# A change to a kernel

A Trainium2 kernel in Tile for eight cores. Each change is traced through the code before it is run; then its result is given, and at the end why.

## The inputs

From the reference program:

~~~python
D_MODEL = 1024
BATCH = 1
SEQ = 256
DEPTH = 2
N_A_LAYERS = DEPTH // 2
N_B_LAYERS = DEPTH - N_A_LAYERS
RMS_EPS = 1e-6
GATED_NORM_EPS = 1e-5
SSM_EXPAND = 2
SSM_D_INNER = SSM_EXPAND * D_MODEL
SSM_HEAD_DIM = 64
SSM_N_HEADS = SSM_D_INNER // SSM_HEAD_DIM
SSM_N_GROUPS = 8
SSM_D_STATE = 128
SSM_CONV = 4
SSM_CHUNK = 128
SSM_CONV_DIM = SSM_D_INNER + 2 * SSM_N_GROUPS * SSM_D_STATE
SSM_IN_DIM = SSM_D_INNER + SSM_CONV_DIM + SSM_N_HEADS
ATT_PATTERNS = ((128, 1), (512, 4), (2048, 16))
ATT_N_GROUPS = len(ATT_PATTERNS)
ATT_HEAD_DIM = 128
ATT_HEADS_PER_GROUP = 8
ATT_KV_HEADS_PER_GROUP = 2
ATT_Q_DIM = ATT_N_GROUPS * ATT_HEADS_PER_GROUP * ATT_HEAD_DIM
ATT_KV_DIM = ATT_N_GROUPS * ATT_KV_HEADS_PER_GROUP * ATT_HEAD_DIM
ATT_OUT_DIM = ATT_HEADS_PER_GROUP * ATT_HEAD_DIM
ROPE_DIM = ATT_HEAD_DIM // 4
ROPE_THETA = 500000.0
FFN_DIM = 2816
FFN_CONV = 3
kernel_name = 'yoco_mamba2_dilated_attn_hybrid'
~~~

The reference program's inputs, by name, type and shape, before any split over the cores:

~~~text
x: bfloat16 [1, 256, 1024]
a_norm: bfloat16 [1, 1024]
ssm_w_in: bfloat16 [1, 1024, 6176]
ssm_conv_w: bfloat16 [1, 4, 4096]
ssm_conv_b: bfloat16 [1, 4096]
ssm_dt_bias: bfloat16 [1, 32]
ssm_a_log: bfloat16 [1, 32]
ssm_d: bfloat16 [1, 32]
ssm_norm: bfloat16 [1, 2048]
ssm_w_out: bfloat16 [1, 2048, 1024]
kv_norm: bfloat16 [1024]
w_kv: bfloat16 [1024, 1536]
b_norm: bfloat16 [1, 1024]
att_w_q: bfloat16 [1, 1024, 3072]
att_w_o: bfloat16 [1, 1024, 1024]
ffn_norm: bfloat16 [2, 1024]
ffn_w_up: bfloat16 [2, 1024, 5632]
ffn_conv_w: bfloat16 [2, 3, 5632]
ffn_w_down: bfloat16 [2, 2816, 1024]
final_norm: bfloat16 [1024]
~~~

## The kernel

This version passes the check below. Parts that the changes do not touch are left out, as marked.

~~~python
import numpy as np
import ml_dtypes
import concourse.bass as bass
import concourse.tile as tile
from concourse import mybir
BF = mybir.dt.bfloat16
F32 = mybir.dt.float32
F16 = mybir.dt.float16
U16 = mybir.dt.uint16
AF = mybir.ActivationFunctionType
ALU = mybir.AluOpType
ENG = mybir.EngineType
# ... lines 13 to 17 left out
D = 1024
T = 256
FF = 2816
FC = 352
NEG = -1.0e30
SCALE = 128.0 ** -0.5
NJ = (128, 128, 96)
def input_shard_spec():
    return {
        "ssm_norm": (None, S8),
# ... lines 28 to 32 left out
        "ffn_w_down": (None, None, S8),
        "final_norm": (S8,),
    }
def _consts():
    p = np.arange(128)[:, None]
    f = np.arange(128)[None, :]
    neg = lambda ok: np.where(ok, 0.0, NEG)
    causal = f <= p
    upper = f >= p
    m4 = (p - f) % 4 == 0
    m16 = (p - f) % 16 == 0
    early = np.concatenate([(p == f), (p <= f), (p > f), neg(upper)], axis=1).astype(ml_dtypes.bfloat16)
    rt = np.zeros((128, 128))
    for i in range(16):
        rt[i + 16, i] = -1.0
        rt[i, i + 16] = 1.0
    late = np.concatenate(
        [neg(causal), neg(causal & m4), neg(causal & m16), neg(upper), neg(upper & m4), neg(upper & m16),
         neg(upper), neg(m4), neg(m16), neg(causal), neg(m4), neg(m16), rt],
        1,
    ).astype(ml_dtypes.bfloat16)
    inv = np.power(np.float32(500000.0), -np.arange(0, 32, 2, dtype=np.float32) / 32)
    ang = np.arange(T, dtype=np.float32)[None, :] * inv[:, None]
    cos = np.ones((128, T), np.float32)
    sin = np.zeros((128, T), np.float32)
    cos[0:16] = np.cos(ang)
    cos[16:32] = np.cos(ang)
    sin[0:16] = np.sin(ang)
    sin[16:32] = np.sin(ang)
    trig = np.concatenate([cos, sin], 1)
    flat = np.concatenate([np.ones((128, T)), np.zeros((128, T))], 1)
    trigs = np.stack([trig] * 6 + [flat] * 2).astype(np.float16)
    sel = np.zeros((8, 128, 256), np.float32)
    for c in range(8):
        sel[c, :, (c // 4) * 128 : (c // 4) * 128 + 128] = np.eye(128)
    return early, late, trigs, sel.astype(np.float16)
def kernel(tc, ins, outs):
    from contextlib import ExitStack
    nc = tc.nc
    with ExitStack() as es:
        P = es.enter_context(tc.sbuf_pool(name="main", bufs=1))
        PS = es.enter_context(tc.psum_pool(name="ps", bufs=1))
        es.enter_context(tc.manual_schedule(engines={ENG.PE, ENG.Activation, ENG.DVE, ENG.Pool, ENG.SP}))
        _body(tc, nc, P, PS, ins, outs[0])
def _body(tc, nc, P, PS, ins, out):
    V, A, G, PE, SP = nc.vector, nc.scalar, nc.gpsimd, nc.tensor, nc.sync
    def sb(name, shape, dt=BF, **kw):
        return P.tile(shape, dt, name=name, **kw)
    def bank(name, shape, dt=F32, tag="mm"):
        return PS.tile(shape, dt, name=name, tag=tag, bufs={"mm": 4, "cv": 2, "sm": 2}[tag])
    def mm(o, l, r, s, e):
        PE.matmul(o, l, r, start=s, stop=e, skip_group_check=True)
    early_np, late_np, trig_np, sel_np = _consts()
    early_d = nc.inline_tensor(early_np, name="c_early")
    late_d = nc.inline_tensor(late_np, name="c_late")
    trig_d = nc.inline_tensor(trig_np, name="c_trig")
    sel_d = nc.inline_tensor(sel_np, name="c_sel")
    x_in = ins["x"]
    w_in = ins["ssm_w_in"]
    pid = SP.partition_id()
    pidg = G.partition_id()
    yall = [sb(f"yall{h}", [128, 8, 2, 128], F16) for h in range(2)]
    xal = {n: [sb(f"xal{n}{h}", [128, 8, 128], F16) for h in range(2)] for n in "abc"}
    hal = {i: [[sb(f"ha{i}{h}{j}", [NJ[j], 8, 128], F16) for j in range(3)] for h in range(2)] for i in range(2)}
    kval = [sb(f"kval{h}", [128, 8, 192], F16) for h in range(2)]
    oal = [sb(f"oal{h}", [128, 8, 128], F16) for h in range(2)]
    pal = [sb(f"pal{h}", [128, 8, 130], U16) for h in range(2)]
    recv = yall + [t for n in "abc" for t in xal[n]] + [t for i in range(2) for h in range(2) for t in hal[i][h]]
    recv += kval + oal + pal
    xt = sb("xt", [128, 2, D], tag="big0")
    ce = sb("ce", [128, 4, 128])
    A.dma_start(out=ce[:], in_=early_d[:].rearrange("p (a b) -> p a b", b=128))
    for t in range(2):
        SP.dma_start(out=xt[:, t, :], in_=x_in[0, t * 128 : t * 128 + 128, :])
    rowa = sb("rowa", [8, 128])
    G.dma_start(out=rowa[:], in_=ins["a_norm"][0, :].rearrange("(a b) -> a b", b=128))
    A.preload_act_table_set(LNEXP)
    def wcols(name, col, n, k=8):
        t = sb(name, [128, k, n], tag=name)
        SP.dma_start(
# ... lines 113 to 178 stand in the diff
    ones = sb("ones", [128, T])
    V.memset(ones[:], 1.0)
    u = sb("u", [128, 4, 3 + T], F16)
    V.memset(u[:, :, 0:3], 0.0)
    uf = [sb(f"uf{j}", [NJ[j], 2, 2 + T], F16) for j in range(3)]
    for j in range(3):
        V.memset(uf[j][:, :, 0:2], 0.0)
    identh = sb("identh", [128, 128], F16)
    V.tensor_copy(identh[:], ident)
# ... lines 188 to 194 stand in the diff
    warm.i = 0
    eps6 = sb("eps6", [128, 1], F32)
    eps5 = sb("eps5", [128, 1], F32)
    V.memset(eps6[:], 1e-6)
    V.memset(eps5[:], 1e-5)
    lns = [sb(f"lns{i}", [128, 129], F32) for i in range(2)]
    def rsq(dst, src, eps, scale=1.0):
        lns.reverse()
# ... lines 203 to 244 stand in the diff
    ea = sb("ea", [128, 4], F32)
    A.activation(ea[:], h12[:, 1, :], AF.Exp)
    A.preload_act_table_set(EXPS)
    dt = sb("dt", [128, 2, 4], F32)
# ... lines 249 to 305 stand in the diff
            mm(fl, ident, uneg[:, None, :].broadcast_to([128, 4, 128]), False, False)
# ... lines 307 to 336 stand in the diff
    M = sb("M", [128, 2, 4, 128], F16)
    cbm = sb("cbm", [128, 2, 128], F16)
    st = sb("st", [128, 256], F16)
    CE = sb("CE", [128, 4, 128], F16)
    yg = sb("yg", [128, 2, T], F32)
    ysq = sb("ysq", [128, 2, T])
    yr = sb("yr", [128, T], F32)
    wn = sb("wn", [128, 2], F32)
    V.tensor_scalar(wn[:], vt[:, 16:18], 0.5, None, ALU.mult)
    ysend = sb("ysend", [128, 2, 2, 128], F16)
    h4 = lambda ap: ap.rearrange("p (h q) -> p h q", q=64)
    def xpose(c):
        xp = bank(f"xp{c}", [128, 256], F16, tag="cv")
        for j in range(2):
            PE.transpose(xp[:, j * 128 : j * 128 + 128], act[:, j, c * 128 : c * 128 + 128], identh[:])
# ... lines 352 to 358 stand in the diff
    for c in range(2):
# ... lines 360 to 370 stand in the diff
        yp[c] = bank(f"yp{c}", [128, 2, 128])
        for j in range(2):
            mm(yp[c][:, j, :], dD[:, j, :], act[:, j, c * 128 : c * 128 + 128], True, False)
            for hh in range(2):
                h = 2 * j + hh
                o = yp[c][hh * 64 : hh * 64 + 64, j, :]
                mm(o, xd[:, c, h * 64 : h * 64 + 64], M[:, c, h, :], False, c == 0)
                if c == 1:
                    mm(o, st[:, h * 64 : h * 64 + 64], CE[:, h, :], False, True)
    def ygate(c):
        s = slice(c * 128, c * 128 + 128)
        V.tensor_tensor(yg[:, :, s], yp[c][:], zs[:, :, s], ALU.mult)
        A.activation(ysq[:, :, s], yg[:, :, s], AF.Square)
        ys_ps = bank(f"ys{c}", [128, 128], tag="sm")
        for j in range(2):
            mm(ys_ps[:], onesD[:], ysq[:, j, s], j == 0, j == 1)
        return ys_ps
    def yout(c, ys_ps):
        s = slice(c * 128, c * 128 + 128)
        rsq(yr[:, s], ys_ps[:], eps5)
        for j in range(2):
            V.scalar_tensor_tensor(ysend[:, c, j, :], yg[:, j, s], wn[:, j : j + 1], yr[:, s], ALU.mult, ALU.mult)
    sems = {}
    def send(key, dst, src, pat):
        sem = cc.sems[len(sems)]
# ... lines 396 to 418 stand in the diff
    ymm(0)
    st_ps = bank("st_ps", [128, 256], tag="cv")
    mm(st_ps[:], Bt[:], xds[:], True, True)
    ys0 = ygate(0)
    A.activation(st[:], st_ps[:], AF.Copy, scale=0.125)
    V.tensor_tensor(CE[:], ebc[:], act[:, 3, None, 128:256].broadcast_to([128, 4, 128]), ALU.mult)
    V.tensor_tensor(M[:, 1], dk[:, 1], cbm[:, 1, None, :].broadcast_to([128, 4, 128]), ALU.mult)
    yout(0, ys0)
# ... lines 427 to 453 stand in the diff
    trigq = sb("trigq", [128, 2, T], F16, tag="wC")
    trigk = sb("trigk", [128, 2, T], F16)
    sel = sb("sel", [128, 2, 128], F16)
    wo = sb("wo", [128, 8, 128], tag="wz")
    fnw = sb("fnw", [128, 128])
    def resid(h, ps, res, tag, sc=1.0):
        xs = sb(f"xs_{tag}{h}", [128, 128], F16)
        V.scalar_tensor_tensor(xs[:], ps[:], sc, res[h][:], ALU.mult, ALU.add)
        send(f"x{tag}{h}", xal[tag][h][:], xs[:], "R p t -> S p R t")
        new = sb(f"res_{tag}{h}", [128, 128], F32)
        V.scalar_tensor_tensor(new[:], ps[:], sc, res[h][:], ALU.mult, ALU.add)
        res[h] = new
        return xs
    def outproj(h):
        op = bank(f"op{h}", [128, 128])
        for k in range(16):
            mm(op[:], w_out[:, k, :], yall[h][:, k // 2, k % 2, :], k == 0, k == 15)
        return resid(h, op, res, "a")
    def squares(x, tag):
        sq = sb(f"sq_{tag}", [128, 8, 128], tag="sq", bufs=2)
        A.activation(sq[:, 0:3], x[:, 0:3], AF.Square)
        V.tensor_tensor(sq[:, 3:8], x[:, 3:8], x[:, 3:8], ALU.mult)
        return sq
    def row_rms(sq, tag):
        ss = bank(f"ss_{tag}", [128, 128], tag="sm")
        for k in range(8):
            mm(ss[:], onesD[:], sq[:, k, :], k == 0, k == 7)
        r = sb(f"r_{tag}", [128, 128], F32)
        rsq(r[:], ss[:], eps6)
        return r
    class Ffn:
        def __init__(self, i, h, x):
            self.i, self.h, self.x = i, h, x
            self.t = f"f{i}{h}"
            self.ps, self.cp = {}, {}
            self.w = wup[i].bitcast(F16)
        def sq(self):
            self.s = squares(self.x, self.t)
        def rms(self):
            self.r = row_rms(self.s, self.t)
        def up(self, j):
            n = NJ[j]
# ... lines 496 to 502 stand in the diff
            V.tensor_tensor(
                uf[j][:, :, o : o + 128], self.ps[j][:n], self.r[:n, None, :].broadcast_to([n, 2, 128]), ALU.mult
            )
        def cv(self, j):
            n = NJ[j]
            o = self.h * 128
            cp = bank(f"fc{self.t}{j}", [128, 2, 128], tag="cv")
            for g in range(2):
                for t in range(3):
                    mm(cp[:n, g], dgu[self.i][j][:, g, t, :], uf[j][:, g, o + t : o + t + 128], t == 0, t == 2)
            sg = sb(f"sg{self.t}{j}", [n, 128], F16, tag=f"sg{j // 2}", bufs=2)
            hs = sb(f"hs{self.t}{j}", [n, 128], F16)
            A.activation(sg[:], cp[:n, 0], AF.Silu)
            V.scalar_tensor_tensor(hs[:], cp[:n, 1], 1.0 / 16, sg[:], ALU.mult, ALU.mult)
            send(f"h{self.t}{j}", hal[self.i][self.h][j][:], hs[:], "R p t -> S p R t")
            return hs
    def ffn_pair(i, x, late=None):
        a, b = Ffn(i, 0, x[0]), Ffn(i, 1, x[1])
        a.sq()
        a.up(0)
        a.rms()
        a.evac(0)
        a.up(1)
        a.evac(1)
        a.up(2)
        b.sq()
        a.evac(2)
# ... lines 530 to 544 stand in the diff
        if late:
            late(last)
    def down(i, h):
        dn = bank(f"dn{i}{h}", [128, 128])
        n = 0
        for j in range(3):
            for r in range(8):
                w = wd[i][:, r, j, :] if j < 2 else wd2[i][:, r, :]
                mm(dn[:], w, hal[i][h][j][:, r, :], n == 0, n == 23)
                n += 1
# ... lines 555 to 598 stand in the diff
    def att_kv(h):
        s = slice(h * 128, h * 128 + 128)
        sq = squares(xb[h], f"at{h}")
        kp = bank(f"kp{h}", [128, 192])
        for k in range(8):
            mm(kp[:, 0:128], wkv[:, k, 0:128].bitcast(F16), xb[h][:, k, :], k == 0, k == 7)
        for k in range(8):
            mm(kp[:, 128:192], xb[h][:, k, :], wkv[:, k, 128:192].bitcast(F16), k == 0, k == 7)
        ss = bank(f"ss_at{h}", [128, 129], tag="sm")
        for k in range(8):
            mm(ss[:, 0:128], onesD[:], sq[:, k, :], k == 0, k == 7)
        for k in range(8):
            mm(ss[:, 128:129], sq[:, k, :], onesD[:, 0:1], k == 0, k == 7)
        r = sb(f"r_at{h}", [128, 129], F32)
        rsq(r[:], ss[:], eps6)
        rb = r[:, None, 0:128].broadcast_to([128, 2, 128])
        rck = sb(f"rck{h}", [128, 2, 128], F32)
        rcq = sb(f"rcq{h}", [128, 2, 128], F32)
        V.tensor_tensor(rck[:], trigk[:, :, s], rb, ALU.mult)
        tk = sb(f"tk{h}", [128, 2, 128], F16)
        V.tensor_tensor(tk[:], kp[:, None, 0:128].broadcast_to([128, 2, 128]), rck[:], ALU.mult)
        A.activation(k_own[:, h, 128:192], kp[:, 128:192], AF.Copy, scale=r[:, 128:129])
        V.tensor_tensor(rcq[:], trigq[:, :, s], rb, ALU.mult)
        rk[h] = (tk, rcq)
    def att_kv2(h):
        tk, rcq = rk[h]
        ro = bank(f"rok{h}", [128, 128], tag="cv")
        mm(ro[:], ident, tk[:, 0, :], True, False)
        mm(ro[:], rt, tk[:, 1, :], False, True)
        A.activation(k_own[:, h, 0:128], ro[:], AF.Copy)
        send(f"k{h}", kval[h][:], k_own[:, h, :], "R p t -> S p R t")
    def att_q(h):
        tk, rcq = rk[h]
        qp = bank(f"qp{h}", [128, 3, 128])
        for g in range(3):
            for k in range(8):
                mm(qp[:, g, :], wq[:, k, g, :].bitcast(F16), xb[h][:, k, :], k == 0, k == 7)
        tq = sb(f"tq{h}", [128, 2, 3, 128], F16)
        for i in range(2):
            V.tensor_tensor(tq[:, i], qp[:], rcq[:, i, None, :].broadcast_to([128, 3, 128]), ALU.mult)
        st_[h] = tq
    def att_q2(h):
        tq = st_[h]
        ro = bank(f"roq{h}", [128, 3, 128], tag="cv")
        mm(ro[:], ident, tq[:, 0], True, False)
        mm(ro[:], rt, tq[:, 1], False, True)
# ... lines 645 to 663 stand in the diff
    mx = sb("mx", [128, 4], F32)
    pT = [sb(f"pT{i}", [128, 3, 128], F16) for i in range(3)]
    dgm = sb("dgm", [128, 2, 128])
    def mask_diag(ps, tr):
        mm(flat(ps[:]), ident, flat(cl[:, 3:6, :] if tr else cl[:, 0:3, :]), True, False)
    def mask_off(ps, tr):
        mm(flat(ps[:]), ident, flat(cl[:, 9:12, :] if tr else cl[:, 6:9, :]), True, False)
    def scores(name, hq, hk, tr, tag):
        ps = bank(name, [128, 3, 128], tag=tag)
        (mask_diag if hq == hk else mask_off)(ps, tr)
        for g in range(3):
            a, b = qT[:, hq, g, :], kT[:, hk, g, :]
            mm(ps[:, g, :], b if tr else a, a if tr else b, False, True)
        return ps
    def maxdiag(h, cols, ncol):
        m = mx[:, cols : cols + 1]
        if ncol == 2:
            V.tensor_tensor(m, m, mx[:, cols + 1 : cols + 2], ALU.max)
        V.tensor_scalar(dgm[:, h, :], ident, m, -1.0, ALU.mult, ALU.mult)
    def sub_exp(ps, h, dst):
        mm(flat(ps[:]), ones[:, 0:128], dgm[:, h, None, :].broadcast_to([128, 3, 128]), False, True)
        A.activation(dst[:], ps[:], AF.Exp)
# ... lines 686 to 745 stand in the diff
    for t in range(2):
        PE.transpose(rt_ps[:, t, :], res[t][:], identf[:])
    rtk = sb("rtk", [128, 2, 128], F32)
    V.tensor_copy(rtk[:], rt_ps[:])
    xf = sb("xf", [128, 2, 128], F32)
    pay = sb("pay", [128, 2, 130], U16)
    junk = sb("junk", [128, 128])
    fr = sb("fr", [128, 2], F32)
    fss = sb("fss", [128, 2], F32)
    ob = sb("ob", [128, 2, 8, 128])
    def fin(t):
        fp = bank(f"fin{t}", [128, 128])
        n = 0
        for j in range(3):
            for r_ in range(8):
                w = wd[1][:, r_, j, :] if j < 2 else wd2[1][:, r_, :]
                mm(fp[:], hal[1][t][j][:, r_, :], w, n == 0, n == 23)
                n += 1
        V.scalar_tensor_tensor(xf[:, t, :], fp[:], 16.0, rtk[:, t, :], ALU.mult, ALU.add)
        A.activation(junk[:], xf[:, t, :], AF.Square, scale=1.0 / 32, accum_out=pay[:, t, 128:130].bitcast(F32))
        V.tensor_tensor(pay[:, t, 0:128].bitcast(BF), xf[:, t, :], fnw[:], ALU.mult)
        send(f"p{t}", pal[t][:], pay[:, t, :], "R p t -> S p R t")
    def emit(t):
        V.tensor_reduce(fss[:, t : t + 1], pal[t][:, :, 128:130].bitcast(F32).rearrange("p r t -> p t r"), X, ALU.add)
        rsq(fr[:, t : t + 1], fss[:, t : t + 1], eps6)
        V.tensor_scalar(ob[:, t, 0:5], pal[t][:, 0:5, 0:128].bitcast(BF), fr[:, t : t + 1], None, ALU.mult)
# ... lines 772 to 778 stand in the diff
    emit(0)
    emit(1)
~~~

## The check

Each version is built for the chip and then run in the instruction-level simulator with its race detector on. The run must end, and the outputs must be finite and agree with the reference within bounds. A version can fail by a data race, a semaphore race, a deadlock, NaN or inf, wrong values, a read of memory that it has not written, or a refusal by the build. The simulator fills memory that was never written with NaN and refuses most reads of bytes that still belong to an earlier tile. Tile gives a tile its slot at its first write; tiles of one tag take their slots in the order in which the code first writes them, while other ready work may be reordered; a deadlock over slots is found when the kernel is built. The race detector takes semaphore waits and drains, with what follows from them, as order. Queue order serves between TensorE's matmuls and transposes, except in the row-tile case below; on another engine it does not order a compute instruction's write after an earlier compute instruction's read, whatever the distance. It also counts as data races, when nothing orders them, two engines on one PSUM bank and 32-partition quadrant, reads included; two matmuls from different row tiles of one tiling mode into one bank and quadrant; and two Pool instructions in which different Q7 cores both read or both write the same 16 partitions, the cores being counted from each operand's start partition. A wait on an engine's compute instruction covers its earlier compute instructions. Most reads of SBUF or PSUM bytes last written under another tensor's name are refused, padding included.

## Change 1, to the kernel above

~~~diff
--- before.py
+++ after.py
@@ -113,66 +113,65 @@
             out=t[:], in_=w_in[0, :, bass.ds(col, n)].rearrange("(k p) c -> p k c", p=128)
         )
         return t
-    rows = sb("rows", [18, 128])
+    rows4 = sb("rows4", [4, 512])
+    rown = sb("rown", [2, 128])
     brow = sb("brow", [1, 4, 128])
     h12 = sb("h12", [128, 3, 4])
-    cw = ins["ssm_conv_w"]
+    cw = ins["ssm_conv_w"][0].rearrange("t (s c) -> t s c", s=4)
     cbias = ins["ssm_conv_b"]
+    SP.dma_start(out=rows4[:, 0:256], in_=ins["ssm_conv_w"][0, :, bass.ds(pid * 256, 256)])
     wdt = wcols("wdt", pid * 4 + 6144, 4)
     wxs = wcols("wxs", pid * 256 + 2048, 256)
-    SP.dma_start(out=rows[0:8, :], in_=cw[0, :, bass.ds(pid * 256, 256)].rearrange("t (j c) -> t j c", c=128))
     wB = wcols("wB", pid * 128 + 4096, 128)
     wC = wcols("wC", pid * 128 + 5120, 128)
     wz = wcols("wz", pid * 256, 256)
+    G.dma_start(out=rows4[:, 256:512].rearrange("t (s c) -> t s c", s=2), in_=cw[:, 2:4, bass.ds(pidg * 128, 128)])
     for i, n in enumerate(("ssm_dt_bias", "ssm_a_log")):
         G.dma_start(out=h12[:, i, :], in_=ins[n][0:1, :].broadcast_to([128, 4]))
-    G.dma_start(out=rows[8:12, :], in_=cw[0, :, bass.ds(pidg * 128 + 2048, 128)])
-    G.dma_start(out=rows[12:16, :], in_=cw[0, :, bass.ds(pidg * 128 + 3072, 128)])
-    G.dma_start(out=rows[16:18, :], in_=ins["ssm_norm"][0, :].rearrange("(j c) -> j c", c=128))
+    G.dma_start(out=rown[:], in_=ins["ssm_norm"][0, :].rearrange("(j c) -> j c", c=128))
     G.dma_start(out=brow[:, 0:2, :], in_=cbias[0:1, bass.ds(pidg * 256, 256)].rearrange("o (j c) -> o j c", c=128))
-    G.dma_start(out=brow[:, 2, :], in_=cbias[0:1, bass.ds(pidg * 128 + 2048, 128)])
-    G.dma_start(out=brow[:, 3, :], in_=cbias[0:1, bass.ds(pidg * 128 + 3072, 128)])
+    G.dma_start(
+        out=brow[:, 2:4, :],
+        in_=cbias[0:1, :].rearrange("o (s c) -> o s c", s=4)[:, 2:4, bass.ds(pidg * 128, 128)],
+    )
     G.dma_start(out=h12[:, 2, :], in_=ins["ssm_d"][0:1, :].broadcast_to([128, 4]))
+    xo = sb("xo", [128, 2, 128])
+    SP.dma_start(
+        out=xo[:], in_=x_in[0, :, bass.ds(pid * 128, 128)].rearrange("(t p) c -> p t c", p=128)
+    )
     w_out = sb("w_out", [128, 16, 128])
     SP.dma_start(out=w_out[:], in_=ins["ssm_w_out"][0].rearrange("(k p) c -> p k c", p=128))
+    rowb = sb("rowb", [32, 128])
+    rowc = sb("rowc", [12, FC])
+    for i, n in enumerate(("kv_norm", "b_norm")):
+        src = ins[n][:] if n == "kv_norm" else ins[n][0, :]
+        G.dma_start(out=rowb[8 * i : 8 * i + 8, :], in_=src.rearrange("(a b) -> a b", b=128))
+    G.dma_start(out=rowb[16:32, :], in_=ins["ffn_norm"][:, :].rearrange("l (a b) -> (l a) b", b=128))
+    G.dma_start(
+        out=rowc[:],
+        in_=ins["ffn_conv_w"].rearrange("l t (g f) -> (l t g) f", g=2)[:, bass.ds(pidg * FC, FC)],
+    )
     wup = [sb(f"wup{i}", [128, 8, 2, FC]) for i in range(2)]
     wd = [sb("wd0", [128, 8, 2, 128]), None]
     wd2 = [sb("wd20", [96, 8, 128]), None]
     def gate(dst, src):
         V.tensor_copy(dst, src)
-    def load_up(i, src=None):
-        for g in range(2):
-            if src is not None:
-                gate(wup[i][0:1, 0, g, 0:1], src)
-            SP.dma_start(
-                out=wup[i][:, :, g, :],
-                in_=ins["ffn_w_up"][i, :, bass.ds(pid * FC + g * FF, FC)].rearrange("(k p) c -> p k c", p=128),
-            )
-    def load_down(i, srcs):
-        dsrc = ins["ffn_w_down"][i].rearrange("(r q) c -> q r c", q=FC)
-        for j in range(2):
-            gate(wd[i][0:1, 0, j, 0:1], srcs[j])
-            SP.dma_start(out=wd[i][:, :, j, :], in_=dsrc[j * 128 : j * 128 + 128])
-        gate(wd2[i][0:1, 0, 0:1], srcs[2])
-        SP.dma_start(out=wd2[i][:], in_=dsrc[256:FC])
-    load_up(0)
-    rowb = sb("rowb", [68, 128])
-    V.memset(rowb[:], 0.0)
-    for i, n in enumerate(("kv_norm", "b_norm")):
-        src = ins[n][:] if n == "kv_norm" else ins[n][0, :]
-        G.dma_start(out=rowb[8 * i : 8 * i + 8, :], in_=src.rearrange("(a b) -> a b", b=128))
-    G.dma_start(out=rowb[16:32, :], in_=ins["ffn_norm"][:, :].rearrange("l (a b) -> (l a) b", b=128))
-    fcw = ins["ffn_conv_w"]
-    for i in range(2):
-        for g in range(2):
-            b0 = 32 + 18 * i + 9 * g
-            G.dma_start(
-                out=rowb[b0 : b0 + 6, :],
-                in_=fcw[i, :, bass.ds(pidg * FC + g * FF, 256)].rearrange("t (j c) -> t j c", c=128),
-            )
-            G.dma_start(
-                out=rowb[b0 + 6 : b0 + 9, 0:96], in_=fcw[i, :, bass.ds(pidg * FC + g * FF + 256, 96)]
-            )
+    def load_up(i, g, src=None):
+        if src is not None:
+            gate(wup[i][0:1, 0, g, 0:1], src)
+        SP.dma_start(
+            out=wup[i][:, :, g, :],
+            in_=ins["ffn_w_up"][i, :, bass.ds(pid * FC + g * FF, FC)].rearrange("(k p) c -> p k c", p=128),
+        )
+    def load_down(i, src):
+        dsrc = ins["ffn_w_down"][i].rearrange("(r q) c -> r q c", q=FC)
+        gate(wd[i][0:1, 0, 0, 0:1], src)
+        SP.dma_start(
+            out=wd[i][:], in_=dsrc[:, 0:256].rearrange("r (q two) c -> q r two c", two=2)
+        )
+        gate(wd2[i][0:1, 0, 0:1], src)
+        SP.dma_start(out=wd2[i][:], in_=dsrc[:, 256:FC].rearrange("r q c -> q r c"))
+    load_up(0, 0)
     ident, tri, stri, uneg = ce[:, 0, :], ce[:, 1, :], ce[:, 2, :], ce[:, 3, :]
     onesD = sb("onesD", [128, 128])
     V.memset(onesD[:], 1.0 / D)
@@ -188,7 +187,7 @@
     identf = sb("identf", [128, 128], F32)
     cc = None
     def warm(n):
-        w = bank(f"warm{warm.i}", [128, 512], tag="sm")
+        w = bank(f"warm{warm.i}", [128, 512], tag="cv")
         warm.i += 1
         for _ in range(n):
             mm(w[:], ident, ce[:].rearrange("p a b -> p (a b)"), True, True)
@@ -203,42 +202,46 @@
         l = lns[0][:, 0 : src.shape[1]]
         A.activation(l, src, AF.Ln, bias=eps[:], scale=scale)
         A.activation(dst, l, AF.Exp, scale=-0.5)
-    warm(6)
+    warm(3)
     ssq = sb("ssq", [128, 2], F32)
     r0 = sb("r0", [128, 2], F32)
     junks = sb("junks", [128, 2, D], tag="big2")
-    A.activation(junks[:, 0, :], xt[:, 0, :], AF.Square, scale=1.0 / 32, accum_out=ssq[:, 0:1])
-    V.tensor_tensor_reduce(junks[:, 1, :], xt[:, 1, :], xt[:, 1, :], 1.0 / D, 0.0, ALU.mult, ALU.add, accum_out=ssq[:, 1:2])
+    onesf = sb("onesf", [128, 128], F32)
+    V.memset(onesf[:], 1.0)
+    for t in range(2):
+        A.activation(junks[:, t, :], xt[:, t, :], AF.Square, scale=1.0 / 32, accum_out=ssq[:, t : t + 1])
     an_ps = bank("an_ps", [128, 8], BF, tag="sm")
     PE.transpose(an_ps[:], rowa[:], ident[0:8, 0:8])
     an = sb("an", [128, 8], F32)
-    xn = sb("xn", [128, 2, D], F16, tag="big1")
-    rsq(r0[:], ssq[:], eps6)
-    for t in range(2):
-        V.tensor_scalar(xn[:, t, :], xt[:, t, :], r0[:, t : t + 1], None, ALU.mult)
     V.tensor_copy(an[:], an_ps[:])
     xT = sb("xT", [128, 8, T], F16)
-    for half in range(2):
-        tp = bank(f"xtp{half}", [128, 4, T], F16)
-        for kk in range(4):
-            k = half * 4 + kk
-            for t in range(2):
-                PE.transpose(tp[:, kk, t * 128 : t * 128 + 128], xn[:, t, k * 128 : k * 128 + 128], identh[:])
-        for kk in range(4):
-            k = half * 4 + kk
-            if kk % 2 == 0:
-                A.activation(xT[:, k, :], tp[:, kk, :], AF.Copy, scale=an[:, k : k + 1])
-            else:
-                V.tensor_scalar(xT[:, k, :], tp[:, kk, :], an[:, k : k + 1], None, ALU.mult)
+    rsq(r0[:], ssq[:], eps6)
+    tps = [bank(f"xtp{b}", [128, 2, T], BF) for b in range(4)]
+    for t in range(2):
+        for k in range(8):
+            PE.transpose(tps[k // 2][:, k % 2, t * 128 : t * 128 + 128], xt[:, t, k * 128 : k * 128 + 128], ident)
+    for k in (0, 1, 6, 7, 2, 3, 4, 5):
+        if k >= 6:
+            A.activation(xT[:, k, :], tps[k // 2][:, k % 2, :], AF.Copy, scale=an[:, k : k + 1])
+        else:
+            V.tensor_scalar(xT[:, k, :], tps[k // 2][:, k % 2, :], an[:, k : k + 1], None, ALU.mult)
+    dgf = sb("dgf", [128, 2, 128], F32)
+    for t in range(2):
+        V.tensor_scalar(dgf[:, t, :], ident, r0[:, t : t + 1], None, ALU.mult)
     dt_ps = bank("dt_ps", [128, 2, 4], tag="sm")
     for t in range(2):
         for k in range(8):
             mm(dt_ps[:, t, :], xT[:, k, t * 128 : t * 128 + 128], wdt[:, k, :], k == 0, k == 7)
+    rr_ps = bank("rr_ps", [128, T], tag="sm")
+    mm(rr_ps[:], onesf[:], dgf[:].rearrange("p t c -> p (t c)"), True, True)
+    rr = sb("rr", [128, T], F32)
+    A.activation(rr[:], rr_ps[:], AF.Copy)
     z4 = sb("z4", [128, 2, 4], F32)
     nab = sb("nab", [128, 2, 4], F32)
     e4 = sb("e4", [128, 2, 4], F32)
     l4 = sb("l4", [128, 2, 4], F32)
-    V.tensor_tensor(z4[:], dt_ps[:], h12[:, None, 0, :].broadcast_to([128, 2, 4]), ALU.add)
+    for t in range(2):
+        V.scalar_tensor_tensor(z4[:, t, :], dt_ps[:, t, :], r0[:, t : t + 1], h12[:, 0, :], ALU.mult, ALU.add)
     V.scalar_tensor_tensor(nab[:], z4[:], -1.0, z4[:], ALU.mult, ALU.min)
     A.activation(e4[:], nab[:], AF.Exp)
     A.activation(l4[:], e4[:], AF.Ln, bias=1.0)
@@ -249,57 +252,66 @@
     adt = sb("adt", [128, 2, 4], F16)
     nadt = sb("nadt", [128, 2, 4], F16)
     dt32 = sb("dt32", [128, 2, 4], F32)
-    V.scalar_tensor_tensor(dt[:], z4[:], 0.0, l4[:], ALU.max, ALU.add)
-    V.scalar_tensor_tensor(
-        adt[:], dt[:], -1.0, ea[:, None, :].broadcast_to([128, 2, 4]), ALU.mult, ALU.mult
-    )
-    V.tensor_scalar(nadt[:], adt[:], -1.0, None, ALU.mult)
-    V.tensor_scalar(dt32[:], dt[:], 32.0, None, ALU.mult)
+    def dt_chain():
+        V.scalar_tensor_tensor(dt[:], z4[:], 0.0, l4[:], ALU.max, ALU.add)
+        V.scalar_tensor_tensor(
+            adt[:], dt[:], -1.0, ea[:, None, :].broadcast_to([128, 2, 4]), ALU.mult, ALU.mult
+        )
+        V.tensor_scalar(nadt[:], adt[:], -1.0, None, ALU.mult)
+        V.tensor_scalar(dt32[:], dt[:], 32.0, None, ALU.mult)
     act = sb("act", [128, 4, T], F16)
     zs = sb("zs", [128, 2, T], F16)
     th = sb("th", [128, 2, T], F32)
     dg = sb("dg", [128, 4, 4, 128])
     pj = {}
     cvp = {}
+    zr = sb("zr", [128, 2, T], F32)
     def proj(i):
         pj[i] = ps = bank(f"pj{i}", [128, T])
         w = [wxs[:, :, 0:128], wxs[:, :, 128:256], wB[:], wC[:], wz[:, :, 0:128], wz[:, :, 128:256]][i]
         for k in range(8):
             mm(ps[:], w[:, k, :], xT[:, k, :], k == 0, k == 7)
-        if i < 4:
-            A.activation(u[:, i, 3 : 3 + T], ps[:], AF.Copy)
+    def evac_u(i):
+        V.tensor_tensor(u[:, i, 3 : 3 + T] if i < 4 else zr[:, i - 4, :], pj[i][:], rr[:], ALU.mult)
     def conv(i):
         cvp[i] = ps = bank(f"cv{i}", [128, T], tag="cv")
         for t in range(4):
             mm(ps[:], dg[:, i, t, :], u[:, i, t : t + T], t == 0, False)
         mm(ps[:], brow[:, i, :], ones[0:1, :], False, True)
-    def silu2(i):
-        ps = cvp[i] if i < 4 else pj[i]
-        e = th[:, i % 2, :]
-        A.activation(e, ps[:], AF.Tanh, scale=0.5)
-        V.scalar_tensor_tensor(act[:, i, :] if i < 4 else zs[:, i - 4, :], e, 1.0, ps[:], ALU.add, ALU.mult)
-    proj(0)
-    vt_ps = bank("vt_ps", [128, 18], BF, tag="sm")
-    PE.transpose(vt_ps[:], rows[:], ident[0:18, 0:18])
+    def tanh(i):
+        ps = cvp[i][:] if i < 4 else zr[:, i - 4, :]
+        A.activation(th[:, i % 2, :], ps, AF.Tanh, scale=0.5)
+    def silu_out(i):
+        ps = cvp[i][:] if i < 4 else zr[:, i - 4, :]
+        V.scalar_tensor_tensor(
+            act[:, i, :] if i < 4 else zs[:, i - 4, :], th[:, i % 2, :], 1.0, ps, ALU.add, ALU.mult
+        )
+    vt_ps = bank("vt_ps", [128, 18], BF, tag="cv")
+    for i in range(4):
+        PE.transpose(vt_ps[:, i * 4 : i * 4 + 4], rows4[:, i * 128 : i * 128 + 128], ident[0:4, 0:4])
+    PE.transpose(vt_ps[:, 16:18], rown[:], ident[0:2, 0:2])
     vt = sb("vt", [128, 18], F32)
     V.tensor_copy(vt[:], vt_ps[:])
-    for i in range(4):
+    def mk_dg(eng, i):
         for t in range(4):
-            c = t * 2 + i if i < 2 else 8 + 4 * (i - 2) + t
-            (V if i < 2 else G).tensor_scalar(dg[:, i, t, :], ident, vt[:, c : c + 1], None, ALU.mult)
+            eng.tensor_scalar(dg[:, i, t, :], ident, vt[:, 4 * i + t : 4 * i + t + 1], None, ALU.mult)
+    proj(0)
+    mk_dg(G, 2)
+    mk_dg(G, 3)
+    mk_dg(V, 0)
+    evac_u(0)
+    mk_dg(V, 1)
+    proj(1)
+    dt_chain()
+    evac_u(1)
     dD = sb("dD", [128, 2, 128])
     dcol = sb("dcol", [128, 2], F32)
-    proj(1)
     dk = sb("dk", [128, 2, 4, 128], F16)
     dd = sb("dd", [128, 4], F32)
     ebc = sb("ebc", [128, 4, 128], F16)
-    cs_ps = bank("cs_ps", [128, 4], tag="sm")
-    mm(cs_ps[:], stri, adt[:, 0, :], True, True)
-    conv(0)
-    A.activation(dd[:], cs_ps[:], AF.Exp)
-    silu2(0)
+    dtd = sb("dtd", [128, 4], F32)
     def seg(c, full):
-        sg = bank(f"sg{c}{full}", [128, 4, 128], tag="mm" if full else "sm")
+        sg = bank(f"sg{c}{full}", [128, 4, 128], tag="sm")
         if full:
             fl = sg[:].rearrange("p h s -> p (h s)")
             mm(fl, tri, nadt[:, c, :, None].broadcast_to([128, 4, 128]), True, False)
@@ -307,30 +319,27 @@
         for h in range(4):
             mm(sg[:, h, :], adt[:, c, h : h + 1].broadcast_to([128, 128]), tri, not full, True)
         return sg
+    conv(0)
+    tanh(0)
+    cs_ps = bank("cs_ps", [128, 4], tag="sm")
+    mm(cs_ps[:], stri, adt[:, 0, :], True, True)
     sg0 = seg(0, True)
-    dtd = sb("dtd", [128, 4], F32)
+    silu_out(0)
+    A.activation(dd[:], cs_ps[:], AF.Exp)
+    conv(1)
+    tanh(1)
+    A.activation(dk[:, 0], sg0[:], AF.Exp)
+    silu_out(1)
+    proj(2)
+    evac_u(2)
     V.tensor_tensor(dtd[:], dt[:, 0, :], dd[:], ALU.mult)
-    conv(1)
-    A.activation(dk[:, 0], sg0[:], AF.Exp)
-    silu2(1)
-    proj(2)
     sge = seg(1, False)
     A.activation(ebc[:], sge[:], AF.Exp)
     proj(3)
+    evac_u(3)
     conv(2)
-    silu2(2)
-    sg1 = seg(1, True)
-    proj(4)
-    conv(3)
-    silu2(3)
-    A.activation(dk[:, 1], sg1[:], AF.Exp)
-    for hh in range(2):
-        V.tensor_scalar(
-            dcol[hh * 64 : hh * 64 + 64, :],
-            h12[hh * 64 : hh * 64 + 64, 2, :].rearrange("p (j h) -> p j h", h=2)[:, :, hh], 0.5, None, ALU.mult,
-        )
-    for j in range(2):
-        V.tensor_scalar(dD[:, j, :], ident, dcol[:, j : j + 1], None, ALU.mult)
+    tanh(2)
+    silu_out(2)
     xd = sb("xd", [128, 2, 256], F16)
     xds = sb("xds", [128, 256], F16)
     Bt = sb("Bt", [128, 128], F16)
@@ -352,7 +361,19 @@
         V.tensor_tensor(h4(xd[:, c, :]), h4(xp[:]), dt32[:, c, :, None].broadcast_to([128, 4, 64]), ALU.mult)
         if c == 0:
             V.tensor_tensor(h4(xds[:]), h4(xp[:]), dtd[:, :, None].broadcast_to([128, 4, 64]), ALU.mult)
+    for hh in range(2):
+        V.tensor_scalar(
+            dcol[hh * 64 : hh * 64 + 64, :],
+            h12[hh * 64 : hh * 64 + 64, 2, :].rearrange("p (j h) -> p j h", h=2)[:, :, hh], 0.5, None, ALU.mult,
+        )
     xpose(0)
+    conv(3)
+    tanh(3)
+    sg1 = seg(1, True)
+    silu_out(3)
+    proj(4)
+    evac_u(4)
+    A.activation(dk[:, 1], sg1[:], AF.Exp)
     bp = bank("bp", [128, 128], F16, tag="sm")
     PE.transpose(bp[:], act[:, 2, 0:128], identh[:])
     gp = bank("gp", [128, 2, 128], tag="sm")
@@ -360,11 +381,16 @@
         mm(gp[:, c, :], act[:, 2, c * 128 : c * 128 + 128], act[:, 3, c * 128 : c * 128 + 128], True, True)
     A.activation(cbm[:].rearrange("p c s -> p (c s)"), gp[:].rearrange("p c s -> p (c s)"), AF.Copy, scale=1.0 / 256)
     A.activation(Bt[:], bp[:], AF.Copy)
+    for j in range(2):
+        V.tensor_scalar(dD[:, j, :], ident, dcol[:, j : j + 1], None, ALU.mult)
     V.tensor_tensor(M[:, 0], dk[:, 0], cbm[:, 0, None, :].broadcast_to([128, 4, 128]), ALU.mult)
     proj(5)
-    silu2(4)
-    silu2(5)
+    tanh(4)
+    evac_u(5)
+    silu_out(4)
+    tanh(5)
     A.preload_act_table_set(LNEXP)
+    silu_out(5)
     xpose(1)
     yp = {}
     def ymm(c):
@@ -396,23 +422,24 @@
         sems[key] = sem
         inc = cc.remote_dma_broadcast_einops(dst, src, remote_sem=sem, repeat=pat)
         cc.wait_inc(sem, inc, acquire=[dst])
-    dgu = [[sb(f"dgu{i}{j}", [NJ[j], 2, 3, NJ[j]], tag=f"dgu{j}") for j in range(3)] for i in range(2)]
-    vb = sb("vb", [128, 68], F32)
+    dgu = [[sb(f"dgu{i}{j}", [NJ[j], 2, 3, NJ[j]]) for j in range(3)] for i in range(2)]
+    vb = sb("vb", [128, 32], F32)
+    vf = sb("vf", [128, 3, 12], F32)
     def mk_dgu(eng, i, j):
         n = NJ[j]
         for g in range(2):
             for t in range(3):
-                b0 = 32 + 18 * i + 9 * g
-                c = b0 + (t * 2 + j if j < 2 else 6 + t)
-                eng.tensor_scalar(dgu[i][j][:, g, t, :], ident[:n, :n], vb[:n, c : c + 1], None, ALU.mult)
+                c = vf[:n, j, (i * 3 + t) * 2 + g : (i * 3 + t) * 2 + g + 1]
+                if eng is A:
+                    A.activation(dgu[i][j][:, g, t, :], ident[:n, :n], AF.Copy, scale=c)
+                else:
+                    eng.tensor_scalar(dgu[i][j][:, g, t, :], ident[:n, :n], c, None, ALU.mult)
     def scale_rows(w, base, ks=range(8), extra=1.0):
         for k in ks:
             if extra == 1.0:
                 V.tensor_scalar(w[:, k].bitcast(F16), w[:, k], vb[:, base + k : base + k + 1], None, ALU.mult)
             else:
                 V.tensor_scalar(w[:, k].bitcast(F16), w[:, k], vb[:, base + k : base + k + 1], extra, ALU.mult, ALU.mult)
-    def wup_rows(i):
-        return wup[i].rearrange("p k g c -> p k (g c)")
     NS = 26
     coll = tc.collective(replica_groups=GRP, shared_outs=[t[:] for t in recv], sems=NS)
     cc = coll.__enter__()
@@ -427,27 +454,30 @@
     send("y0", yall[0][:], ysend[:, 0], "R p j t -> S p R j t")
     ymm(1)
     ys1 = ygate(1)
-    vb_ps = bank("vb_ps", [128, 68], BF, tag="sm")
-    PE.transpose(vb_ps[:], rowb[:], ident[0:68, 0:68])
+    vb_ps = bank("vb_ps", [128, 32], BF, tag="sm")
+    PE.transpose(vb_ps[:], rowb[:], ident[0:32, 0:32])
+    vf_ps = bank("vf_ps", [128, 3, 12], BF, tag="sm")
+    for j in range(3):
+        n = NJ[j]
+        src = rowc[:, j : j + 255 : 2] if j < 2 else rowc[:, 256:352]
+        PE.transpose(vf_ps[:n, j, :], src, ident[0:12, 0:12])
     yout(1, ys1)
     send("y1", yall[1][:], ysend[:, 1], "R p j t -> S p R j t")
+    g0 = ysend[0:1, 1, 1, 0:1]
+    load_up(0, 1, g0)
     V.tensor_copy(vb[:], vb_ps[:])
-    xo = sb("xo", [128, 2, 128])
-    gate(xo[0:1, 0, 0:1], ysend[0:1, 1, 1, 0:1])
-    SP.dma_start(
-        out=xo[:], in_=x_in[0, :, bass.ds(pid * 128, 128)].rearrange("(t p) c -> p t c", p=128)
-    )
+    V.tensor_copy(vf[:, 0:2], vf_ps[:, 0:2])
+    V.tensor_copy(vf[:96, 2], vf_ps[:96, 2])
+    scale_rows(wup[0][:, :, 0, :], 16)
     for j in range(3):
-        mk_dgu(G, 0, j)
-    scale_rows(wup_rows(0), 16)
-    g0 = ysend[0:1, 1, 1, 0:1]
-    load_down(0, [g0] * 3)
+        mk_dgu(A, 0, j)
     res = [sb(f"res0{h}", [128, 128], F32) for h in range(2)]
     xo_ps = bank("xo_ps", [128, T], BF, tag="sm")
     for t in range(2):
         PE.transpose(xo_ps[:, t * 128 : t * 128 + 128], xo[:, t, :], ident)
     for h in range(2):
-        A.activation(res[h][:], xo_ps[:, h * 128 : h * 128 + 128], AF.Copy)
+        V.tensor_copy(res[h][:], xo_ps[:, h * 128 : h * 128 + 128])
+    warm(5)
     wkv = sb("wkv", [128, 8, 192], tag="big1")
     wq = sb("wq", [128, 8, 3, 128], tag="big2")
     cl = sb("cl", [128, 13, 128], tag="wxs")
@@ -496,7 +526,7 @@
             self.ps[j] = ps = bank(f"up{self.t}{j}", [128, 2, 128])
             for g in range(2):
                 for k in range(8):
-                    mm(ps[:n, g], self.w[:, k, g, j * 128 : j * 128 + n], self.x[:, k, :], k == 0, k == 7)
+                    mm(ps[:n, g], self.w[:, k, g, j : j + 255 : 2] if j < 2 else self.w[:, k, g, 256:FC], self.x[:, k, :], k == 0, k == 7)
         def evac(self, j):
             n = NJ[j]
             o = 2 + self.h * 128
@@ -530,15 +560,15 @@
         b.up(0)
         b.rms()
         A.preload_act_table_set(SILU)
+        b.up(1)
+        b.evac(0)
+        b.up(2)
         a.cv(0)
-        b.evac(0)
+        b.evac(1)
         a.cv(1)
+        b.evac(2)
         a.cv(2)
-        b.up(1)
-        b.evac(1)
         b.cv(0)
-        b.up(2)
-        b.evac(2)
         b.cv(1)
         last = b.cv(2)
         A.preload_act_table_set(LNEXP)
@@ -555,44 +585,53 @@
         return dn
     outproj(0)
     xs1 = outproj(1)
+    warm(5)
+    scale_rows(wup[0][:, :, 1, :], 16)
     g1 = xs1[0:1, 0:1]
+    load_down(0, g1)
     gate(wkv[0:1, 0, 0:1], g1)
     gate(wkv[0:1, 0, 128:129], g1)
+    gate(trigq[0:1, 0, 0:1], g1)
+    gate(wq[0:1, 0, 0, 0:1], g1)
+    def load_q(q):
+        SP.dma_start(
+            out=wq[:, :, q, :],
+            in_=ins["att_w_q"][0, :, bass.ds(pid * 128 + q * 1024, 128)].rearrange("(k p) c -> p k c", p=128),
+        )
     SP.dma_start(
         out=wkv[:, :, 0:128], in_=ins["w_kv"][:, bass.ds(pid * 128, 128)].rearrange("(k p) c -> p k c", p=128)
     )
     SP.dma_start(
         out=wkv[:, :, 128:192], in_=ins["w_kv"][:, bass.ds(pid * 64 + 1024, 64)].rearrange("(k p) c -> p k c", p=128)
     )
-    gate(trigq[0:1, 0, 0:1], g1)
     SP.dma_start(out=trigq[:], in_=trig_d[0].rearrange("p (a b) -> p a b", b=T))
     SP.dma_start(out=trigk[:], in_=trig_d[bass.ds(pid, 1)].rearrange("o p (a b) -> (o p) a b", b=T))
+    SP.dma_start(out=sel[:], in_=sel_d[bass.ds(pid, 1)].rearrange("o p (a b) -> (o p) a b", b=128))
+    load_q(0)
+    for j in range(3):
+        mk_dgu(G, 1, j)
     def late0(last):
         g = last[0:1, 0:1]
-        for q in range(3):
+        for q in (1, 2):
             gate(wq[0:1, 0, q, 0:1], g)
-            SP.dma_start(
-                out=wq[:, :, q, :],
-                in_=ins["att_w_q"][0, :, bass.ds(pid * 128 + q * 1024, 128)].rearrange("(k p) c -> p k c", p=128),
-            )
-        SP.dma_start(out=sel[:], in_=sel_d[bass.ds(pid, 1)].rearrange("o p (a b) -> (o p) a b", b=128))
-        SP.dma_start(out=cl[:], in_=late_d[:].rearrange("p (a b) -> p a b", b=128))
+            load_q(q)
     ffn_pair(0, xal["a"], late=late0)
     scale_rows(wkv, 0)
     for h in range(2):
         dn = down(0, h)
         xs = resid(h, dn, res, "b", 16.0)
+    warm(5)
     g = xs[0:1, 0:1]
+    gate(cl[0:1, 0, 0:1], g)
+    SP.dma_start(out=cl[:], in_=late_d[:].rearrange("p (a b) -> p a b", b=128))
     gate(wo[0:1, 0, 0:1], g)
     SP.dma_start(out=wo[:], in_=ins["att_w_o"][0].rearrange("(k p) c -> p k c", p=128))
-    load_up(1, g)
     scale_rows(wq.rearrange("p k g c -> p k (g c)"), 8, extra=SCALE)
     rt = cl[:, 12, :]
     k_own = sb("k_own", [128, 2, 192], F16)
     kT = sb("kT", [128, 2, 3, 128], F16)
     qT = sb("qT", [128, 2, 3, 128], F16)
     v = sb("v", [128, 2, 384], F16)
-    msel = sb("msel", [128, 2], F32)
     xb = xal["b"]
     rk = {}
     st_ = {}
@@ -645,19 +684,18 @@
         A.activation(qT[:, h], ro[:], AF.Copy)
     def att_sel(h):
         kh = kval[h][:, 0:6, 0:128].rearrange("p (g s) t -> p g s t", s=2)
-        tmp = sb(f"ktmp{h}", [128, 3, 128], F16)
-        V.tensor_scalar(tmp[:], kh[:, :, 0, :], msel[:, 0:1], None, ALU.mult)
-        V.scalar_tensor_tensor(kT[:, h], kh[:, :, 1, :], msel[:, 1:2], tmp[:], ALU.mult, ALU.add)
-        vp = bank(f"vp{h}", [128, 128], tag="sm")
+        vh = kval[h][:, :, 128:192].rearrange("p (g s f) d -> p g s f d", g=2, s=2)
+        kp = bank(f"ks{h}", [128, 3, 128], tag="sm")
         for s in range(2):
-            mm(vp[:], kval[h][:, 6 + s, 0:128], sel[:, s, :], s == 0, s == 1)
-        vh = kval[h][:, :, 128:192].rearrange("p (g s f) d -> p g s f d", g=2, s=2)
-        tmv = sb(f"vtmp{h}", [128, 2, 2, 64], F16)
-        vo = v[:, h, 128:384].rearrange("p (g f d) -> p g f d", g=2, f=2)
+            mm(kp[:], sel[:, s, :], kh[:, :, s, :], s == 0, s == 1)
+        A.activation(kT[:, h], kp[:], AF.Copy)
+        vp = bank(f"vs{h}", [128, 3, 128], tag="sm")
+        for s in range(2):
+            mm(vp[:, 0, :], kval[h][:, 6 + s, 0:128], sel[:, s, :], s == 0, s == 1)
         for g in range(2):
-            V.tensor_scalar(tmv[:, g], vh[:, g, 0], msel[:, 0:1], None, ALU.mult)
-            V.scalar_tensor_tensor(vo[:, g], vh[:, g, 1], msel[:, 1:2], tmv[:, g], ALU.mult, ALU.add)
-        A.activation(v[:, h, 0:128], vp[:], AF.Copy)
+            for s in range(2):
+                mm(vp[:, 1 + g, :], sel[:, s, :], vh[:, g, s], s == 0, s == 1)
+        A.activation(v[:, h, :], vp[:].rearrange("p g d -> p (g d)"), AF.Copy)
     def flat(ap):
         return ap.rearrange("p g s -> p (g s)")
     X = mybir.AxisListType.X
@@ -686,60 +724,64 @@
     def av(h, parts):
         ov = bank(f"ov{h}", [128, 2, 128])
         n = len(parts) * 3
-        for which in range(2):
+        for which in (1, 0):
             i = 0
             for hk, p in parts:
                 for g in range(3):
                     l = v[:, hk, g * 128 : g * 128 + 128] if which == 0 else ones[:, 0:128]
                     mm(ov[:, which, :], l, p[:, g, :], i == 0, i == n - 1)
                     i += 1
-        rd = sb(f"rd{h}", [128, 128], F32)
+            if which == 1:
+                ld = sb(f"ld{h}", [128, 128], F32)
+                rd = sb(f"rd{h}", [128, 128], F32)
+                A.activation(ld[:], ov[:, 1, :], AF.Ln)
+                A.activation(rd[:], ld[:], AF.Exp, scale=-1.0)
         os_ = sb(f"osend{h}", [128, 128], F16)
-        V.reciprocal(rd[:], ov[:, 1, :])
         V.tensor_tensor(os_[:], ov[:, 0, :], rd[:], ALU.mult)
         send(f"o{h}", oal[h][:], os_[:], "R p t -> S p R t")
         return os_
-    for h in range(2):
-        V.tensor_reduce(msel[:, h : h + 1], sel[:, h, :], X, ALU.add)
     att_kv(0)
-    att_q(0)
     att_kv2(0)
     att_kv(1)
-    att_q2(0)
     att_kv2(1)
+    kg = k_own[0:1, 1, 0:1]
+    load_up(1, 0, kg)
+    load_up(1, 1, kg)
     wd[1] = sb("wd1", [128, 8, 2, 128], tag="big0")
     wd2[1] = sb("wd21", [96, 8, 128], tag="wB")
-    load_down(1, [k_own[0:1, 1, 0:1]] * 3)
+    load_down(1, kg)
     SP.dma_start(out=fnw[:], in_=ins["final_norm"][None, :].broadcast_to([128, 128]))
+    att_q(0)
     att_q(1)
+    att_q2(0)
     att_sel(0)
     s00 = scores("s00", 0, 0, False, "mm")
     t00 = scores("t00", 0, 0, True, "cv")
     V.tensor_reduce(mx[:, 0:1], flat(s00[:]), X, ALU.max)
     maxdiag(0, 0, 1)
     att_q2(1)
-    sub_exp(t00, 0, pT[0])
     att_sel(1)
     s10 = scores("s10", 1, 0, False, "mm")
+    s11 = scores("s11", 1, 1, False, "mm")
+    sub_exp(t00, 0, pT[0])
     V.tensor_reduce(mx[:, 1:2], flat(s10[:]), X, ALU.max)
-    os0 = av(0, [(0, pT[0])])
-    g2 = os0[0:1, 0:1]
-    s11 = scores("s11", 1, 1, False, "mm")
     V.tensor_reduce(mx[:, 2:3], flat(s11[:]), X, ALU.max)
     maxdiag(1, 1, 2)
     t10 = scores("t10", 1, 0, True, "cv")
     t11 = scores("t11", 1, 1, True, "cv")
+    os0 = av(0, [(0, pT[0])])
     sub_exp(t10, 1, pT[1])
     sub_exp(t11, 1, pT[2])
+    scale_rows(wup[1][:, :, 0, :], 24)
     os1 = av(1, [(0, pT[1]), (1, pT[2])])
-    for j in range(3):
-        mk_dgu(G, 1, j)
-    scale_rows(wup_rows(1), 24)
+    scale_rows(wup[1][:, :, 1, :], 24)
+    warm(2)
     for h in range(2):
         ao = bank(f"ao{h}", [128, 128])
         for k in range(8):
             mm(ao[:], wo[:, k, :], oal[h][:, k, :], k == 0, k == 7)
         resid(h, ao, res, "c")
+    warm(5)
     V.tensor_copy(identf[:], ident)
     rt_ps = bank("rt_ps", [128, 2, 128], tag="sm")
     ffn_pair(1, xal["c"])
@@ -772,7 +814,7 @@
         A.activation(ob[:, t, 5:8], pal[t][:, 5:8, 0:128].bitcast(BF), AF.Copy, scale=fr[:, t : t + 1])
         rows_ = out[0, t * 128 : t * 128 + 128, :]
         SP.dma_start(out=rows_[:, 0:640], in_=ob[:, t, 0:5].rearrange("p r c -> p (r c)"))
-        A.dma_start(out=rows_[:, 640:1024], in_=ob[:, t, 5:8].rearrange("p r c -> p (r c)"))
+        (A if t else SP).dma_start(out=rows_[:, 640:1024], in_=ob[:, t, 5:8].rearrange("p r c -> p (r c)"))
     fin(0)
     fin(1)
     coll.__exit__(None, None, None)
~~~

### Trace

**Step 1. Inventory, in diff order.**
- Loads: `rows` becomes `rows4` [4,512] and `rown` [2,128]; `rowb` shrinks to [32,128]; `rowc` [12,352] is new; `xo` loads ungated; `load_up` goes per g; `load_down` uses one pair-interleaved DMA.
- `warm` moves from tag sm to cv.
- Front end: both squares on A; raw `xt` is transposed into four mm banks; `rr` is applied after projection; new `onesf`, `dgf`, `rr`, `zr`.
- `vt_ps` goes to cv, full `seg` to sm; conv, tanh and silu are reordered.
- `dgu` loses its shared tags; new `vf`, `vf_ps` (sm); `mk_dgu` on A for layer 0.
- FFN `up` uses step-2 columns; `b.evac` precedes `a.cv`.
- Attention: `msel` is removed, `att_sel` uses matmuls into sm, `av` runs the sum first and uses Ln/Exp; loads are regated; output DMA on SP for t=0.

**Step 2. Do the conv weights keep their meaning?** `cw` has c=1024, so `cw[:, 2:4, ds(pidg*128,128)]` starts at 2048+128·pid and 3072+128·pid, the old addresses. Transposing `rows4[:, i*128:...]` puts taps t at columns 4i+t, which `mk_dg` reads; `rown` fills 16:18, which `wn` reads. Output byte starts 0, 8, 16, 24, 32 and counts 4 and 2 are even aligned pairs, so the pair rule for 2-byte transposes does no harm. All 18 columns are written before `tensor_copy`.

**Step 3. Is moving the RMS factor sound?** `xT` is now x·an. `rr_ps` = ones.T @ diag(r0), so every partition of column n holds r0[n]. `evac_u` multiplies pj by rr for u (i<4) and `zr` (4,5). dt has tokens on partitions and takes `r0[:, t:t+1]` as its scalar. All six projections and dt receive the factor exactly once. Each VectorE instruction has one PSUM tensor. `u[:, :, 0:3]` stays zero.

**Step 4. Front-end slots.** mm: xtp0..3 fill four; pj0 takes a bank after the xT copies, which precede it. A reads only tps[3], V only tps[0..2], so banks are not shared by the readers. sm: an_ps, dt_ps, rr_ps: the first is read before rr_ps is written. Then cs_ps and sg0 (dt_ps and rr_ps read earlier), sge, sg1, bp, gp: gp needs sg1, whose reader `A.activation(dk[:, 1], sg1[:]...)` is earlier. cv: warm0, vt_ps, cv0, cv1, cv2, xp0, cv3, xp1, st_ps; each slot's readers stand before the next claimant. No cycle arises here.

**Step 5. Tanh buffers.** `th[:, i % 2]`: tanh(2) overwrites slot 0 after silu_out(0); tanh(3) slot 1 after silu_out(1); tanh(4) after silu_out(2); tanh(5) after silu_out(3). Tile orders each overwrite behind those reads. `zr[:,1]` is written by `evac_u(5)` before `tanh(5)`. LNEXP is preloaded after the last tanh; Ln for l4 precedes EXPS.

**Step 6. Does vf_ps deadlock in sm?** At `ys1 = ygate(1)` the sm tiles are ys0 and ys1. `vb_ps` takes ys0's slot, since yout(0) stands earlier. `vf_ps` is third: vb_ps is read later, and ys1 is read by `yout(1, ys1)`, printed after the vf_ps transposes. So PE's transpose waits for the Ln on A. That Ln needs only ys1's matmuls, already queued ahead on PE, plus eps and `lns`; nothing in A or V before it needs vf_ps. A runs it, ys1 is released, PE proceeds. The wait is one-way, not a cycle, as other engines' ready work may go on. xo_ps then follows the vb copy.

**Step 7. FFN permutation.** `up(0)` takes columns 0,2,..,254; `up(1)` 1,3,..,255; both 128 long; `up(2)` 256:352. `rowc[:, j:j+255:2]` transposes the same channels. `load_down` maps row 2q+two to wd[q, r, two], equal to channel 2p+j. All three agree. `rowc` row (l·3+t)·2+g equals the index in `mk_dgu`. For j=2 only 96 rows of vf are written and `vf[:n]` reads 96. The output starts 0, 24 and 48 bytes are word aligned. vb needs 0..31 only.

**Step 8. b.evac before a.cv.** b writes uf columns 130..257; a.cv reads at most 2+127=129. b.cv reads 128.., with a's 128 and 129 intact. mm holds b0, b1, b2 with a's three already evacuated: fits in four. dgu 0 and 1 now have separate bytes, so G building layer 1 early overwrites nothing A built.

**Step 9. Loads and gates.** Tag reuse: wkv is now big1's sole user, wq follows junks, cl follows wxs, trigq follows wC, wo follows wz, wd1 follows xt, wd21 follows wB. Every earlier tile's last reader is in the front end. wq's three q blocks are loaded (0, then 1 and 2) before its `scale_rows`. wup[0] g=1 is loaded behind `g0` and scaled before `ffn_pair`. wup[1] is loaded after kg and scaled per g, both before `ffn_pair(1)`.

**Step 10. att_sel.** sel holds an identity at s=c//4 and zero elsewhere, so summing two matmuls copies the chosen head. kp is 384 fp32 columns, 1536 bytes, one bank. For `vp[:, 1 + g, :]` against [128,2,64], `seg` already pairs a flat output with a 3-D moving operand. Three groups in vp run one after another, so a later first_mm clears bits of finished groups only. ks0, vs0, ks1, vs1 each follow their readers.

**Step 11. av and scores.** Is A's read of ov[:,1] racing PE writing ov[:,0] in one bank? The Trainium skill's PSUM page says a collision is by bank and quadrant whatever the columns. Tile's bank tracker serializes same-bank pairs of two engines within one tensor, and the Ln stands before the which=0 matmuls. Exp(−Ln(sum)) is 1/sum with a positive sum; both functions are in LNEXP. cv: t00 and roq1, then t10 and t11 after sub_exp(t00) and the qT copy. mm: s00, s10, s11, ov0 have room.

**Step 12. Semaphores and space.** Sends remain 2+2+6+2+2+2+2+6+2=26=NS. Growth is about 4 KiB for dgu plus roughly 5 KiB of small tiles, partly offset by xn, rows and tmp tiles; the whole total cannot be formed with lines missing.

**Step 13. Weighing.** No fault was followed to failure. The riskiest access is the vf_ps claim on sm while ys1 is unread; `rsq(yr[:, s], ys_ps[:], eps5)`, independent of vf_ps, closes it. The forecast is a pass, with residual risk in the builder's slot handling.

Verdict before the run: it passes the check (chance of passing: 80 in 100).

### Result

The version was refused by the build.

~~~text
ValueError: Not enough space for pool "main" with 212.40625 kb per partition, max_allocated=0 in MemoryType.SB. There was 207.8740234375 kb per partition left
Pool allocated at kernel.py:73
~~~

## Trying a fix

Step 12 left the space total open, and that total is the fault. Pool "main" wants 212.40625 KiB per partition where 207.8740234375 KiB is left, about 4.53 KiB too much. Untagging `dgu` added 1536 + 1536 + 1152 bytes, 4.125 KiB; `zr`, `rr`, `dgf`, `onesf` and others added more. Removing `xn` left `big1` to `wkv` alone, 3072 bytes, beside a separate 4096-byte `xT`. Restoring the `dgu` tags would fall short by itself, and layer 1's early Pool build would then wait on layer 0's later readers. This repair shares bytes between tiles whose lives are well apart. `xT` is last read in `proj(5)`, long before the gates on `wkv`, so `big1` can hold both: 3 KiB saved. `dg` is last read in `conv(3)` and `ob` is first written in `emit(0)`, both 4096 bytes: 4 KiB saved.

~~~diff
--- before.py
+++ after.py
@@ -215,5 +215,5 @@
     an = sb("an", [128, 8], F32)
     V.tensor_copy(an[:], an_ps[:])
-    xT = sb("xT", [128, 8, T], F16)
+    xT = sb("xT", [128, 8, T], F16, tag="big1")
     rsq(r0[:], ssq[:], eps6)
     tps = [bank(f"xtp{b}", [128, 2, T], BF) for b in range(4)]
@@ -263,5 +263,5 @@
     zs = sb("zs", [128, 2, T], F16)
     th = sb("th", [128, 2, T], F32)
-    dg = sb("dg", [128, 4, 4, 128])
+    dg = sb("dg", [128, 4, 4, 128], tag="big3")
     pj = {}
     cvp = {}
@@ -795,5 +795,5 @@
     fr = sb("fr", [128, 2], F32)
     fss = sb("fss", [128, 2], F32)
-    ob = sb("ob", [128, 2, 8, 128])
+    ob = sb("ob", [128, 2, 8, 128], tag="big3")
     def fin(t):
         fp = bank(f"fin{t}", [128, 128])
~~~

The total falls by 7 KiB to 205.40625 KiB, below 207.8740234375. Each new sharer is first written after its predecessor's last reader in the code, so no slot cycle arises. Each part of `wkv` and `ob` is written before it is read, so no stale bytes are met, and neither pair is a receive buffer. The remaining risk is a fault that the refusal hid, such as the `vf_ps` slot or a semaphore race; the traced orders speak for a pass. Chance of passing: 80 in 100.

The patched version passed the check.

The run confirms that the pool fits and that the two shared slots bring no refusal or race; the patched version was not run on a chip. It does not show that either sharing would do alone, but the arithmetic needs both: 3 KiB or 4 KiB is below the 4.53 KiB excess. The patch cures the fault for the check and keeps the whole change, the separate `dgu` sets included. Nothing else needs mending.

## Why change 1 failed

In a `bufs=1` SBUF pool each tag keeps its own bytes for the whole kernel, its number of slots (two for `bufs=2`) times its largest tile, and the sum over the tags must fit. A tile without a tag goes by its own name, which is used once here, and so shares with nothing. The kernel before the change fitted because `dgu` used one slot for both layers and it had no `zr`, `rr`, `dgf`, `onesf`, `rowc` or `ld` tiles. The change adds 11,584 bytes per partition and takes away about 3,600, so its net growth of nearly 8,000 bytes meets only about 3.2 KiB of spare room.

On a chip. The build refuses this version, so no program exists and nothing reaches a chip.

The trace in hindsight. Step 12 went wrong: "Growth is about 4 KiB for dgu plus roughly 5 KiB of small tiles, partly offset by xn, rows and tmp tiles; the whole total cannot be formed with lines missing." The small tiles come to 7360 bytes, with `rows` already subtracted: `zr` 2048; `dgf` and `rr` 1024 each; the two `ld` tiles 1024 together; `rows4` with `rown` in place of `rows` 1024; `rowc` 704; `onesf` 512. The remaining offset is about 3.5 KiB: 2560 for the `ktmp` and `vtmp` tiles, 1024 for `big1`, and `msel`.

It was assumed that the omitted lines hold tiles. They stand before `_body`, or are printed in the diff, so every `sb(...)` was available to be added up, with 32-byte rounding and one slot per tag (two for `bufs=2`).

Step 9 noted "wkv is now big1's sole user", but step 12 put no number on the offset for `xn`, which is 1024 bytes and not its full 4096. Its charge of about 4 KiB for the separate `dgu` bytes of step 8 was right. Step 13 forecast a pass because it weighed the `vf_ps` slot as the riskiest point and left the space of the pool out. The patched version passes with the `vf_ps` lines unchanged.

To carry over. When a change adds tiles to a nearly full pool or drops a shared tag there, add up every tag's bytes per partition, its number of slots times its largest tile, count a tile of few partitions like any other, and compare with the roughly 208 KiB that the Trainium skill's SBUF page leaves usable.
